# A change to a kernel

A Trainium2 kernel in raw Bass. Each change is traced through the code before it is run; then its result is given, and at the end why.

## The inputs

From the reference program:

~~~python
D_MODEL = 1024
BATCH = 1
SEQ = 512
DEPTH = 1
N_HEADS = 8
HEAD_DIM = 64
V_DIM = 2 * HEAD_DIM
ROPE_THETA = 10000.0
Q_BLOCK = 128
SSM_GROUP = 16
SSM_GROUPS = 32
SSM_WIDTH = SSM_GROUP * SSM_GROUPS
SSM_STATE = 64
DT_MIN = 0.001
DT_MAX = 0.1
D_FF = 2816
CONV_WIDTH = 3
EPS = 1e-6
QK_COLS = N_HEADS * 2 * HEAD_DIM
V_COLS = N_HEADS * V_DIM
GATE_COLS = 2 * D_MODEL
IN_COLS = 2 * QK_COLS + V_COLS + SSM_WIDTH + GATE_COLS
N_ATTN_HEADS = 8
ATTN_WIDTH = N_ATTN_HEADS * HEAD_DIM
DILATED_PATTERNS = ((128, 1), (512, 4), (2048, 16))
SPAN = 128
MAX_DILATION = 16
PAD_MULT = MAX_DILATION * SPAN
LRU_WIDTH = D_MODEL // 2
N_LRU_BLOCKS = 8
LRU_BLOCK = LRU_WIDTH // N_LRU_BLOCKS
CONV_WIDTH_2 = 4
LRU_C = 8.0
MIX_WIDTH = ATTN_WIDTH + LRU_WIDTH
IN_WIDTH = 3 * ATTN_WIDTH + 2 * LRU_WIDTH
D_FF_2 = 4 * D_MODEL
NORM_EPS = 1e-6
_drawn_inputs = setup_inputs
def setup_inputs(seed=0):
    out = dict(first_inputs(seed))
    for name, value in second_inputs(seed + 1).items():
        if name != "x":
            out[name + "_2"] = value
    return out
def setup_inputs(seed=0):
    import zlib
    import numpy as np
    out = dict(_drawn_inputs(seed))
    spreads = {}
    factors = {'q_norm_gain': 4.401,
     'k_norm_gain': 5.575,
     'lambda_q1': 64.0,
     'subln_gain': 3.762,
     'ssm_a_re': 64.0,
     'ssm_a_im': 32.296,
     'ssm_log_dt': 34.336,
     'ssm_b_re': 45.744,
     'ssm_b_im': 46.008,
     'ssm_c_re': 45.88,
     'ssm_c_im': 45.752,
     'b_glu': 49.986,
     'norm2_gain': 3.644,
     'conv_b': 3.052,
     'b_rgate_2': 64.0,
     'b_igate_2': 64.0,
     'mix_norm_pre_2': 7.285,
     'mix_norm_post_2': 8.0,
     'mlp_norm_pre_2': 8.0,
     'mlp_norm_post_2': 8.0,
     'conv_b_2': 8.0}
    for name, (base, spread) in spreads.items():
        noise = np.random.default_rng([zlib.crc32(name.encode()), seed]).standard_normal(out[name].shape)
        drawn = base * np.exp(spread * noise) if base else spread * noise
        out[name] = __import__('jax').numpy.asarray(drawn.astype(out[name].dtype))
    for name, factor in factors.items():
        out[name] = (out[name] * factor).astype(out[name].dtype)
    return out
~~~

## The kernel

This version passes the check below. Parts that the changes do not touch are left out, as marked.

~~~python
from contextlib import ExitStack
import concourse.bass as bass
from concourse import mybir
P = 128
T = 512
D = 1024
KT = D // P
HEADS = 8
QB = T // P
FF1 = 2816 // P
FF2 = 4096 // P
SSM_T = 512 // P
LANE_T = 2048 // P
# ... lines 14 to 16 left out
STEP = 8
NCH = T // STEP
GRP = 16
# ... lines 20 to 22 left out
RING = 4
# ... lines 24 to 29 left out
AX = mybir.AxisListType
C_ID, C_ONES, C_BLK, C_ROT, C_MULT, C_EPS, C_EPS64, C_HPI = 0, 128, 256, 384, 512, 1024, 1025, 1026
N_CONST = 1028
M_ID, M_TRI, M_UNI = 0, 128, 256
# ... lines 34 to 45 left out
def ffn_order(tiles):
    n = len(chunks_of(tiles))
    out = [("up", 0)]
    for c in range(1, n):
        out += [("up", c), ("down", c - 1)]
# ... lines 51 to 59 stand in the diff
        u += [(s, i) for i in range(a, b) for s in ("fgate", "fval")] if kind == "up" else \
            [("down", c, m) for m in range(KT)]
# ... lines 62 to 70 left out
UNITS = unit_order()
UNIT = {name: n for n, name in enumerate(UNITS)}
TILE = {}
# ... lines 74 to 81 left out
        TILE[_n] = _o
        _o += 1
    TILES_AFTER.append(_o)
SPLIT = {}
# ... lines 86 to 88 left out
    SPLIT[_n] = _o
    _o += _w
GR_AT = [[], [0], [1], [], [2, 3]]
SRC = {}
_o = 0
for _n, _w in (("norm1", 8), ("s", 4), ("mix", 8), ("norm2", 8), ("act", FF1), ("norm3", 8), ("rec", 4),
               ("act2", FF2)):
    SRC[_n] = _o
# ... lines 97 to 108 stand in the diff
        if 0 <= g < HEADS:
            x.append(("vt", g))
# ... lines 111 to 141 left out
XUSE, YUSE, SUSE = ({name: n for n, name in enumerate(names)} for names in aux_order())
def build(nc, weights, x_dram, consts, rope, masks, params, ssm_b, ssm_c, lru_w, out):
    with ExitStack() as ctx:
        def sb(name, shape, dt=F32, scope=ctx):
            return scope.enter_context(nc.sbuf_tensor(name, shape, dt))
        def sem(name):
            return ctx.enter_context(nc.semaphore(name))
# ... lines 149 to 151 left out
        x_hi = sb("x_hi", [P, KT, T], F32R)
        x_lo = sb("x_lo", [P, KT, T], F32R)
# ... lines 154 to 156 left out
        hid = sb("hid", [P, KT, T])
        pairs = sb("pairs", [P, 4, T])
        nrm, sqr = pairs[:, 0:2], pairs[:, 2:4]
# ... lines 160 to 162 left out
        with ExitStack() as first:
            gates = sb("gates", [P, 16, T], scope=first)
            y5 = sb("y5", [P, SSM_T, T], scope=first)
            with ExitStack() as s:
                gt = sb("gt", [P, 2, LANE_T, STEP + 1, GRP], scope=s)
                toep = sb("toep", [P, 2 * LANE_T, P], scope=s)
# ... lines 169 to 171 left out
                m16 = sb("m16", [P, GRP], scope=s)
                skip = sb("skip", [P, SSM_T, GRP], scope=s)
            with ExitStack() as s:
                rtab = sb("rtab", [P, 2, T], scope=s)
                kq_raw = sb("kq_raw", [P, 2, T], scope=s)
                kq_rs = sb("kq_rs", [P, 3, T], scope=s)
                rope_a = sb("rope_a", [P, 2, T], scope=s)
# ... lines 179 to 184 stand in the diff
                pt = sb("pt", [P, QB, T], scope=s)
                soft = sb("soft", [P, 2, 8], scope=s)
# ... lines 187 to 216 left out
        b_in = gates[:, 12:14, :].rearrange("p a t -> p (a t)").rearrange("p (s r m) -> p s r m", r=2, m=P)
        c_in = gates[:, 14:16, :]
        u_rows = pairs[:].rearrange("p a t -> p (a t)").rearrange("p (g c) -> p g c", c=NCH)
        mag_t = gates[:, 14:16, :].rearrange("p a t -> p (a t)").rearrange("p (n c) -> p n c", c=NCH)
# ... lines 221 to 227 stand in the diff
        toep_flat = toep[:].rearrange("p g m -> p (g m)")
# ... lines 229 to 238 stand in the diff
        def psum(name, shape):
            return ctx.enter_context(nc.psum_tensor(name, shape, F32))
        pg = [psum(f"pg{b}", [P, T]) for b in range(2)]
        px, py = psum("px", [P, T]), psum("py", [P, T])
        ps = [psum(f"ps{b}", [P, 2, T]) for b in range(2)]
        w_landed = [sem(f"w_landed{s}") for s in range(RING)]
        hi_done, lo_done = sem("hi_done"), sem("lo_done")
        tile_done = sem("tile_done")
        pg_free = [sem(f"pg_free{b}") for b in range(2)]
        px_full, px_free = sem("px_full"), sem("px_free")
        py_full, py_free = sem("py_full"), sem("py_free")
        ps_full, ps_free = sem("ps_full"), [sem(f"ps_free{b}") for b in range(2)]
        src_done, xhi_done, xlo_done = sem("src_done"), sem("xhi_done"), sem("xlo_done")
        x_landed = [sem(f"x_landed{n}") for n in range(4)]
        m_landed = sem("m_landed")
        c_landed, p_landed, s_landed, r_landed, l_landed, x2_landed = (
            sem(n) for n in ("c_landed", "p_landed", "s_landed", "r_landed", "l_landed", "x2_landed"))
        stored = sem("stored")
        sq_done, sq_read, rstd_ready = sem("sq_done"), sem("sq_read"), sem("rstd_ready")
        sq5_read, gained = sem("sq5_read"), sem("gained")
# ... lines 259 to 265 stand in the diff
        rs_k, rs_q, rs_o = sem("rs_k"), sem("rs_q"), sem("rs_o")
        cnv_act, silu_done, res_done, fin_done = sem("cnv_act"), sem("silu_done"), sem("res_done"), sem("fin_done")
        fin_mul, fin_pool = sem("fin_mul"), sem("fin_pool")
        xc_act, xc_done, la_done, tt_dve, tt_act, lru_h = (sem(n) for n in ("xc_act", "xc_done", "la_done", "tt_dve", "tt_act", "lru_h"))
        pv2_hi, cnv_done, gelu2_done, acc_done = sem("pv2_hi"), sem("cnv_done"), sem("gelu2_done"), sem("acc_done")
        ident = cst[:, C_ID:C_ID + P]
# ... lines 272 to 274 left out
        mult = cst[:, C_MULT:C_MULT + T]
        ident_b = msk[:, M_ID:M_ID + P]
        def par(name, i=0):
            a, w = PARAMS[name]
            return prm[:, a + i:a + i + 1]
        def pars(name):
            a, w = PARAMS[name]
            return prm[:, a:a + w]
        def cc(i):
            return cst[:, i:i + 1]
        def evacuated(eng, name):
            eng.wait_ge(pg_free[TILE[name] % 2], TILE[name] // 2 + 1)
        def px_read(eng, name):
            eng.wait_ge(px_free, XUSE[name] + 1)
        def py_read(eng, name):
            eng.wait_ge(py_free, YUSE[name] + 1)
        def ps_read(eng, name):
            eng.wait_ge(ps_free[SUSE[name] % 2], SUSE[name] // 2 + 1)
        def ps_ready(eng, name):
            eng.wait_ge(ps_full, SUSE[name] + 1)
            return ps[SUSE[name] % 2]
        block = ctx.enter_context(nc.Block())
        @block.sync
        def _(sp):
# ... lines 299 to 304 left out
            sp.dma_start(prm[:], params).then_inc(p_landed, 16)
            weights_to(1)
            sp.dma_start(msk_raw, masks).then_inc(m_landed, 16)
            sp.dma_start(b_in[:], ssm_b).then_inc(s_landed, 16)
            sp.dma_start(c_in[:], ssm_c).then_inc(s_landed, 16)
            weights_to(2)
            weights_to(3)
            def next_weights(u):
                sp.wait_ge(lo_done, u + 1 - RING)
                sp.dma_start(w_raw[:, u % RING], weights[u].rearrange("p (k m) -> p k m", k=KT))\
                    .then_inc(w_landed[u % RING], 16)
            for u in range(RING, 2 * RING):
                next_weights(u)
            for t in range(SSM_T):
                evacuated(sp, ("u", t))
                sp.dma_start(u_dram.rearrange("g i s c -> (g i) (s c)")[P * t:P * t + P], hid[:, t]).then_inc(u_out, 16)
                if t < 3:
                    next_weights(2 * RING + t)
            sp.wait_ge(u_out, 16 * SSM_T)
# ... lines 324 to 330 stand in the diff
            sp.wait_ge(toep_zero, 1)
            sp.wait_ge(k_out, 16)
# ... lines 333 to 351 stand in the diff
                        .then_inc(w_landed[s], 16)
            for u in range(full * RING, len(UNITS)):
                next_weights(u)
            for k in range(KT):
                sp.wait_ge(fin_pool if k % 2 else fin_done, k // 2 + 1)
                sp.dma_start(out[:, k], hid[:, k]).then_inc(stored, 16)
            sp.wait_ge(stored, 16 * KT)
        @block.gpsimd
        def _(pool):
            def lo(u, s):
                pool.wait_ge(hi_done, u + 1)
                pool.tensor_tensor(w_lo[:, s], w_raw[:, s], w_hi[:, s].bitcast(F32), ALU.subtract)\
# ... lines 364 to 370 stand in the diff
                for v in range(first, inner * RING):
                    lo(v, v % RING)
                with pool.Fori(inner, outer) as r:
                    for s in range(RING):
# ... lines 375 to 377 left out
            pool.wait_ge(lo_done, SSM_LO[1])
# ... lines 379 to 381 left out
            for m in range(1, KT, 2):
                pool.wait_ge(fin_mul, m + 1)
                pool.tensor_tensor(hid[:, m], hid[:, m], acc[:, m], ALU.add).then_inc(fin_pool, 1)
        @block.tensor
        def _(pe):
            def tile(u, o, xh, xl, first_split=None, ks=range(KT), off=0, ahead_of=None):
                s, bank = u % RING, pg[o % 2]
                pe.wait_ge(lo_done, u + 1)
                if o >= 2:
                    pe.wait_ge(pg_free[o % 2], o // 2)
                ks = list(ks)
                for n, k in enumerate(ks):
                    if ahead_of is not None:
                        ahead_of(k)
                    if first_split is not None:
                        pe.wait_ge(xlo_done, first_split + n + 1)
                    wh, wl = w_hi[:, s, off + k, :], w_lo[:, s, off + k, :]
                    pe.matmul(bank[:], wh, xh(k), start=n == 0, stop=False)
                    pe.matmul(bank[:], wh, xl(k), start=False, stop=False)
                    last = pe.matmul(bank[:], wl, xh(k), start=False, stop=n == len(ks) - 1)
                last.then_inc(tile_done, 1)
            def named(name, xh, xl, **kw):
                tile(UNIT[name], TILE[name], xh, xl, **kw)
            def model(t_hi, t_lo):
                return (lambda k: t_hi[:, k]), (lambda k: t_lo[:, k])
# ... lines 407 to 413 left out
            def s_use(name):
                n = SUSE[name]
                if n >= 2:
                    pe.wait_ge(ps_free[n % 2], n // 2)
                return ps[n % 2]
# ... lines 419 to 442 left out
            def flat(bank):
                return bank[:].rearrange("p a t -> p (a t)")
            def into_turns(half):
                for r in range(2):
                    bank = flat(s_use((("er", half), r)))
                    pe.wait_ge(e_made, r + 1)
                    for n in range(LANE_T // 2):
                        last = pe.transpose(bank[:, P * n:P * n + P], e_lane[:, r, LANE_T // 2 * half + n, :], ident)
                    last.then_inc(ps_full, 1)
            def chunk_inputs():
                ps_read(pe, (("er", 1), 0))
                ps_read(pe, (("er", 1), 1))
                pe.wait_ge(u_in, 16 * STEP)
                for r in range(2):
                    bank = flat(s_use(("e", r)))
                    for n in range(LANE_T):
                        for h in range(2):
                            last = pe.matmul(bank[64 * h:64 * h + 64, NCH * n:NCH * n + NCH],
                                             e_sb[:, r, n, 64 * h:64 * h + 64], u_rows[:, 2 * n + h, :], start=True, stop=True)
                    last.then_inc(ps_full, 1)
            def kernels():
                x_use("kt")
                pe.wait_ge(g_made, 1)
                for t in range(SSM_T):
                    for r in range(2):
                        for q in range(4):
                            n = 4 * t + q
# ... lines 470 to 493 stand in the diff
                    input_turns()
            for g in range(16):
                named(("gate", g), XH, XL)
                for step in after_gate.get(g, ()):
                    step()
            def scores(h, i):
                bank, w = s_use(("s", h, i)), P * (i + 1)
# ... lines 501 to 504 left out
                for c in range(2):
                    last = pe.matmul(bank[:, c, P * i:w], ident_b, msk[:, M_TRI:M_TRI + P], start=False, stop=True)
                last.then_inc(ps_full, 1)
            def turn(h, i):
                bank = s_use(("t", h, i))
                pe.wait_ge(combed, 4 * h + i + 1)
                for j in range(i + 1):
                    last = pe.transpose(bank[:, 0, P * j:P * j + P], pa[:, i % 2, P * j:P * j + P], ident)
                last.then_inc(ps_full, 1)
            def kq_sums(h, name, n):
                x_use(("ssq_" + name, h))
                evacuated(pe, (name, h))
                pe.matmul(px[:], block_ones, kq_sq[n], start=True, stop=True).then_inc(px_full, 1)
# ... lines 518 to 525 stand in the diff
                if h < HEADS:
                    named(("k", h), XH, XL)
                if attends:
                    x_use(("vt", g))
                    evacuated(pe, ("v", g))
                    for j in range(QB):
                        last = pe.transpose(px[:, P * j:P * j + P], v_raw[:, P * j:P * j + P], ident)
# ... lines 533 to 540 stand in the diff
                    ps_read(pe, ("t", h - 2, 2))
                    ps_read(pe, ("t", h - 2, 3))
                    for j in range(QB):
                        last = pe.matmul(py[:, P * j:T], vv[:, h % 2, j, :], pt[:, j, P * j:T],
                                         start=j == 0, stop=j == QB - 1)
                    last.then_inc(py_full, 1)
# ... lines 547 to 553 stand in the diff
                if h < HEADS:
                    kq_sums(h, "k", 0)
# ... lines 556 to 562 left out
                if h < HEADS:
# ... lines 564 to 577 stand in the diff
            for m in range(KT):
                named(("out", m), MH, ML, first_split=SPLIT["mix"] if m == 0 else None)
            statistic(2)
            def ffn(tiles, ups, down, split_in, split_act, hi, lo_, stat_n):
                order = ffn_order(tiles)
                for kind, c in order:
# ... lines 584 to 590 left out
                    else:
                        for m in range(KT):
                            named((down, c, m), lambda k: hi[:, c % 2, k], lambda k: lo_[:, c % 2, k], ks=range(b - a),
                                  first_split=SPLIT[split_act] + a if m == 0 else None)
# ... lines 595 to 685 left out
        def _(act):
            sent = {}
            def put(ins, s):
                ins.then_inc(s, 1)
                sent[s.name] = sent.get(s.name, 0) + 1
                return sent[s.name]
# ... lines 692 to 699 left out
            def ahead(name):
                hi(UNIT[name] + RING - 1)
            def done(name):
                act.wait_ge(tile_done, TILE[name] + 1)
                return pg[TILE[name] % 2][:]
            def free(ins, name):
                ins.then_inc(pg_free[TILE[name] % 2], 1)
# ... lines 707 to 710 left out
            def split_hi(group, k, dst, src):
                act.wait_ge(src_done, SRC[group] + k + 1)
                put(act.activation(dst, src, ACT.Copy), xhi_done)
# ... lines 714 to 721 left out
            def ln_and_exp():
                act.preload_act_table_set("natural_log_exp_and_others")
# ... lines 724 to 754 left out
            for t in range(SSM_T):
# ... lines 756 to 760 left out
                if t == 0:
                    for r in range(2):
                        act.activation(b_lane[:, r], ps_ready(act, ("bt", r))[:, 0, :], ACT.Copy)\
                            .then_inc(ps_free[SUSE[("bt", r)] % 2], 1)
            def gate(g):
                ahead(("gate", g))
                free(act.activation(gates[:, g], done(("gate", g)), ACT.Sigmoid), ("gate", g))
            for g in range(16):
                if g == 14:
                    act.wait_ge(scanned, 1)
                gate(g)
                if g in (2, 3):
                    for r in range(2):
                        use = (("er", g - 2), r)
# ... lines 775 to 794 stand in the diff
                for c in range(2):
                    kw = {"accum_out": sums[:, i % 2, 2 + c:3 + c]} if sums is not None else {}
                    ins = act.activation(dst[:, c, 0:w], bank[:, c, 0:w], ACT.Exp, bias=negmax[:, i % 2, c:c + 1], **kw)
                    ins.then_inc(ps_free[SUSE[use] % 2] if c else act_c, 1)
# ... lines 799 to 802 left out
            def turned(h, i):
                w = P * (i + 1)
                bank = ps_ready(act, ("t", h, i))
                act.activation(pt[:, 0:i + 1, P * i:w], bank[:, 0, 0:w].rearrange("p (j q) -> p j q", q=P), ACT.Copy)\
                    .then_inc(ps_free[SUSE[("t", h, i)] % 2], 1)
# ... lines 808 to 814 left out
            def head_root(use, n, eps, scale, ready):
                px_ready(use)
                act.activation(kq_rs[:, n], px[:], ACT.Ln, bias=cc(eps), scale=scale).then_inc(px_free, 1)
                px_read(act, use)
                put(act.activation(kq_rs[:, n], kq_rs[:, n], ACT.Exp, scale=-0.5), ready)
            def glu(m):
# ... lines 821 to 829 stand in the diff
                attends = 0 <= g < HEADS
                if h < HEADS:
                    kq_out(h, "k", 0, "kg")
                if attends:
                    px_ready(("vt", g))
                    act.activation(vv[:, g % 2], px[:].rearrange("p (j d) -> p j d", d=P), ACT.Copy).then_inc(px_free, 1)
                    exps1(g, 0)
# ... lines 837 to 847 stand in the diff
                    act.activation(hid[:, h - 2], py[:], ACT.Copy).then_inc(py_free, 1)
# ... lines 849 to 858 stand in the diff
                    head_root(("ssq_k", h), 0, C_EPS, 1.0 / 64, rs_k)
# ... lines 860 to 866 left out
                if h < HEADS:
                    ahead(("v", h))
# ... lines 869 to 880 stand in the diff
                put(act.activation(x_hi[:, h], hid[:, h], ACT.Copy), xhi_done)
            for m in range(KT):
                ahead(("attn", m))
                if m == 2:
                    act.wait_ge(xlo_done, SPLIT["o"] + KT)
                    act.dma_start(hid[:], x_dram).then_inc(x2_landed, 16)
# ... lines 887 to 894 left out
            for kind, c in order:
                a, b = chunks_of(FF1)[c]
                if kind == "up":
                    if c >= 2:
                        act.wait_ge(tile_done, TILE[("down", c - 2, KT - 1)] + 1)
# ... lines 900 to 1024 left out
        def _(dve):
            sent = {}
            def put(ins, s):
                ins.then_inc(s, 1)
                sent[s.name] = sent.get(s.name, 0) + 1
                dve.wait_ge(s, sent[s.name])
            def link(ins):
                put(ins, dve_c)
            def done(name):
                dve.wait_ge(tile_done, TILE[name] + 1)
                return pg[TILE[name] % 2][:]
            def free(ins, name):
                ins.then_inc(pg_free[TILE[name] % 2], 1)
                evacuated(dve, name)
            def tt_(out_, a, b, op=ALU.mult):
                return dve.tensor_tensor(out_, a, b, op)
# ... lines 1041 to 1044 left out
            def split_lo(n, dst, src, hi_):
                dve.wait_ge(xhi_done, n + 1)
                put(tt_(dst, src, hi_.bitcast(F32), ALU.subtract), xlo_done)
# ... lines 1048 to 1108 left out
            def lo(u):
                dve.wait_ge(hi_done, u + 1)
                tt_(w_lo[:, u % RING], w_raw[:, u % RING], w_hi[:, u % RING].bitcast(F32), ALU.subtract).then_inc(lo_done, 1)
            def times(dst, t0, a, b, c, d, op):
                tt_(dst, a, b)
                link(tt_(t0, c, d))
                return tt_(dst, dst, t0, op)
# ... lines 1116 to 1138 left out
            def powers(i, d):
                return pw[:, i, 0:d].rearrange("p d (n o) -> p n d o", o=1).broadcast_to([P, LANE_T, d, GRP])
            def spread(a, d):
                return a.rearrange("p n (o c) -> p n o c", o=1).broadcast_to([P, LANE_T, d, GRP])
# ... lines 1143 to 1147 left out
            for r in range(2):
                last = tt_(b_eff[:, r], b_wide[:, r, :, 0], b_wide[:, r, :, 1], ALU.add)
# ... lines 1150 to 1154 left out
            dve.wait_ge(lo_done, SSM_LO[0])
# ... lines 1156 to 1164 left out
            for r in range(2):
                last = tt_(c_raw[:, r], c_wide[:, r, :, 0], c_wide[:, r, :, 1], ALU.add)
            link(last)
            tt_(c_eff[:, 0], c_raw[:, 0], scalar(L_CR))
            tt_(c_t[:, 0], c_raw[:, 1], scalar(L_CI))
            tt_(c_eff[:, 1], c_raw[:, 0], scalar(L_CI))
# ... lines 1171 to 1179 stand in the diff
            dve.memset(turn_t[:, 0, :, 0:1], 1.0)
            link(dve.memset(turn_t[:, 1, :, 0:1], 0.0))
            for k in range(6):
                n = 1 << k
                def at_n(i):
                    return lane[:, i, :].rearrange("p (t o) -> p t o", o=1).broadcast_to([P, LANE_T, n])
                old_c, old_s = turn_t[:, 0, :, 0:n], turn_t[:, 1, :, 0:n]
                new_c, new_s = turn_t[:, 0, :, n:2 * n], turn_t[:, 1, :, n:2 * n]
                t0 = gt_flat[:, 0:LANE_T * n].rearrange("p (t n) -> p t n", n=n)
                t1 = gt_flat[:, T:T + LANE_T * n].rearrange("p (t n) -> p t n", n=n)
                tt_(new_c, old_c, at_n(pc))
                tt_(t0, old_s, at_n(pn))
                tt_(new_s, old_s, at_n(pc))
                link(tt_(t1, old_c, at_n(pn)))
                tt_(new_c, new_c, t0, ALU.subtract)
                link(tt_(new_s, new_s, t1, ALU.add))
                if k < 5:
# ... lines 1197 to 1203 stand in the diff
            link(dve.tensor_copy(mag_t, lane[:, L_M8, :].rearrange("p (n o) -> p n o", o=1).broadcast_to([P, LANE_T, NCH])))
            link(dve.memset(mag_t[:, :, 0:1], 0.0))
            def lanes(bank):
# ... lines 1207 to 1210 left out
            tt_(vz[:, 0], in_re, co)
            tt_(v_m[:, 1], in_re, si).then_inc(ps_free[0], 1)
            tt_(vz[:, 1], in_im, co)
# ... lines 1214 to 1250 stand in the diff
            link(ts(lam_t[:, 6:7], par("subln"), 1.0 - LAM_INIT, ALU.mult))
            dve.wait_ge(lane_act, 4)
# ... lines 1253 to 1259 left out
            link(stt(lcf[:, 4], lcf[:, 4], 1.0, lcf[:, 2], ALU.add, ALU.mult))
            link(ts(lcf[:, 5], pars("lru"), -1.0, ALU.mult, 0.0, ALU.max))
# ... lines 1262 to 1269 stand in the diff
            def combine(h, i):
                w, s = P * (i + 1), soft[:, i % 2]
                ps_read(dve, ("s", h, i))
# ... lines 1273 to 1279 left out
            def turned(h, i):
                w = P * (i + 1)
                bank = ps_ready(dve, ("t", h, i))
                dve.tensor_copy(pt[:, 0:i + 1, P * i:w], bank[:, 0, 0:w].rearrange("p (j q) -> p j q", q=P))\
                    .then_inc(ps_free[SUSE[("t", h, i)] % 2], 1)
                ps_read(dve, ("t", h, i))
            def rope_step(h, name, n, ready, dst):
# ... lines 1287 to 1289 left out
                tt_(rope_a[:, 1], py[:], rtab[:, 1]).then_inc(py_free, 1)
                py_read(dve, ("rot_" + name, h))
# ... lines 1292 to 1297 stand in the diff
                attends = 0 <= g < HEADS
                if attends:
                    maximum(("s", g, 0), P, 0, soft)
                    maximum(("s", g, 1), 2 * P, 1, soft)
# ... lines 1302 to 1335 stand in the diff
                if m < KT:
                    free(tt_(nrm[:, m % 2], done(("attn", m)), gates[:, m]), ("attn", m))
                    evacuated(dve, ("attn", m))
# ... lines 1339 to 1347 left out
            def lo_after(name):
                u = UNIT[name] + RING - 1
                dve.wait_ge(hi_done, u + 1)
                tt_(w_lo[:, u % RING], w_raw[:, u % RING], w_hi[:, u % RING].bitcast(F32), ALU.subtract).then_inc(lo_done, 1)
# ... lines 1352 to 1605 left out
~~~

## The check

Each version is built for the chip and then run in the instruction-level simulator with its race detector on. The run must end, and the outputs must be finite and agree with the reference within bounds. A version can fail by a data race, a semaphore race, a deadlock, NaN or inf, wrong values, a read of memory that it has not written, or a refusal by the build. The simulator fills memory that was never written with NaN and refuses most reads of bytes that still belong to an earlier tile.

## Change 1, to the kernel above

~~~diff
--- before.py
+++ after.py
@@ -51,9 +51,10 @@
     return out + [("down", n - 1)]
 def unit_order():
     u = [("u", t) for t in range(SSM_T)] + [("gate", g) for g in range(16)]
+    u += [("glu", n) for n in range(2)]
     for h in range(HEADS):
         u += [("k", h), ("q", h), ("v", h)]
-    u += [("glu", n) for n in range(2)] + [("ssm", n) for n in range(4)]
+    u += [("ssm", n) for n in range(4)]
     u += [("attn", m) for m in range(KT)] + [("out", m) for m in range(KT)]
     for kind, c in ffn_order(FF1):
         a, b = chunks_of(FF1)[c]
@@ -97,12 +98,12 @@
     _o += _w
 (L_DT, L_Z, L_TH, L_N, L_R, L_MAG, L_TANH, L_S, L_C, L_SIN, L_CM1, L_COS, L_NR, L_NI, L_CR, L_CI,
  L_T1, L_T2, L_T3, L_C2, L_S2, L_C4, L_S4, L_M8) = range(24)
-SSM_LO = (7, 23)
+SSM_LO = (7, 25)
 VECTOR_LO = (UNIT[("fgate", 0)] + RING - 1, UNIT[("down", len(chunks_of(FF1)) - 1, KT - 1)] + RING)
 PI_1, PI_2, PI_3 = 6.28125, 0.0019350051879882812, 3.0199159795074593e-07
 def aux_order():
     x, y, s = [("stat", 1), "lam", "kt"], [], []
-    for name in ("bt", ("er", 0), ("er", 1), "e", "y"):
+    for name in ("bt", ("er", 0), ("er", 1), "e", ("y", 0), ("y", 1), "yt"):
         s += [(name, 0), (name, 1)]
     for h in range(HEADS + 2):
         g = h - 1
@@ -179,6 +180,9 @@
                 kk = sb("kk", [P, 2, T], scope=s)
                 qq = sb("qq", [P, 2, T], scope=s)
                 v_raw = sb("v_raw", [P, T], scope=s)
+                with ExitStack() as s2:
+                    g_hi = sb("g_hi", [P, SSM_T, T], F32R, scope=s2)
+                    g_lo = sb("g_lo", [P, SSM_T, T], F32R, scope=s2)
                 vv = sb("vv", [P, 2, QB, P], scope=s)
                 pr = sb("pr", [P, 2, 2, T], scope=s)
                 pa = sb("pa", [P, 2, T], scope=s)
@@ -221,7 +225,6 @@
         b_lane = hid[:, 4:6, :]
         c_eff = hid[:, 6, :].rearrange("p (r n c) -> p r n c", r=2, c=GRP)
         b_eff = hid[:, 7, :].rearrange("p (r n c) -> p r n c", r=2, c=GRP)
-        y_rows = hid[:, 4:8, :].rearrange("p a t -> p (a t)").rearrange("p (g c) -> p g c", c=NCH)
         turn_t = y5[:].rearrange("p a t -> p (a t)").rearrange("p (r n c) -> p r n c", r=2, c=NCH)
         e_lane = toep[:].rearrange("p (r n) m -> p r n m", r=2)
         gt_flat = gt[:].rearrange("p r n d c -> p (r n d c)")
@@ -229,10 +232,13 @@
         e_flat = e_sb[:].rearrange("p r n m -> p (r n m)")
         vz = e_flat[:, 0:2 * LANE_T * NCH].rearrange("p (r n c) -> p r n c", r=2, c=NCH)
         v_m = e_flat[:, 2 * LANE_T * NCH:4 * LANE_T * NCH].rearrange("p (r n c) -> p r n c", r=2, c=NCH)
+        y_tok = [a.rearrange("p (t s m) -> p t s m", t=2, s=STEP) for a in
+                 (hid[0:NCH, 4:8, :].rearrange("p a t -> p (a t)"), e_flat[0:NCH, 0:2 * LANE_T * NCH])]
+        states_t = turn_t
         kt = rstd[:].rearrange("p (s m) -> p s m", m=P)
         msk_raw = gates[:, 0:2, :].rearrange("p a t -> p (a t)")[:, 0:N_MASK]
         kq_sq = [sqr[:, 0], sqr[:, 1], nrm[:, 0]]
-        u_dram, y_dram = (nc.dram_tensor(n, (2 * LANE_T, GRP, STEP, NCH), F32).ap() for n in ("u_dram", "y_dram"))
+        u_dram = nc.dram_tensor("u_dram", (2 * LANE_T, GRP, STEP, NCH), F32).ap()
         k_dram = nc.dram_tensor("k_dram", (2 * LANE_T, GRP, P), F32).ap()
         def mix(m):
             return gates[:, 8 + m]
@@ -259,7 +265,7 @@
         lane_act, lane_dve, lam_dve = sem("lane_act"), sem("lane_dve"), sem("lam_dve")
         e_made, g_made, scanned, states, toep_zero, kt_made = (
             sem(n) for n in ("e_made", "g_made", "scanned", "states", "toep_zero", "kt_made"))
-        u_out, u_in, k_out, k_in, y_out, y_in = (sem(n) for n in ("u_out", "u_in", "k_out", "k_in", "y_out", "y_in"))
+        u_out, u_in, k_out, k_in = (sem(n) for n in ("u_out", "u_in", "k_out", "k_in"))
         gelu_done = sem("gelu_done")
         act_c, dve_c = sem("act_c"), sem("dve_c")
         roped, maxed, combed, o_sq, o_done = (sem(n) for n in ("roped", "maxed", "combed", "o_sq", "o_done"))
@@ -324,7 +330,7 @@
             for r in range(STEP):
                 sp.dma_start(u_rows[GRP * r:GRP * r + GRP], u_dram[:, :, STEP - 1 - r, :].rearrange("g i c -> i g c"))\
                     .then_inc(u_in, 16)
-            for u in range(2 * RING + 3, 20):
+            for u in range(2 * RING + 3, 16):
                 next_weights(u)
             sp.wait_ge(kt_made, 1)
             sp.dma_start(k_dram.rearrange("(s j) i m -> (j i) s m", j=STEP), kt).then_inc(k_out, 16)
@@ -333,19 +339,8 @@
             for r in range(STEP):
                 sp.dma_start(toep[GRP * r:GRP * r + GRP, :, GRP * (STEP - 1 - r):P],
                              k_dram[:, :, 0:GRP * (r + 1)].rearrange("g i m -> i g m")).then_inc(k_in, 16)
-            for u in (20, 21):
-                next_weights(u)
-            ps_read(sp, ("y", 0))
-            ps_read(sp, ("y", 1))
-            for r in range(STEP):
-                sp.dma_start(y_dram[:, :, r, :].rearrange("g i c -> i g c"), y_rows[GRP * r:GRP * r + GRP]).then_inc(y_out, 16)
-            sp.wait_ge(y_out, 16 * STEP)
-            for t in range(SSM_T):
-                sp.dma_start(hid[:, t], y_dram.rearrange("g i s c -> (g i) (s c)")[P * t:P * t + P]).then_inc(y_in, 16)
-            for u in range(22, 24):
-                next_weights(u)
             full = len(UNITS) // RING
-            with sp.Fori(24 // RING, full) as r:
+            with sp.Fori(16 // RING, full) as r:
                 for s in range(RING):
                     sp.wait_ge(lo_done, r * RING + (s + 1 - RING))
                     sp.dma_start(w_raw[:, s], weights[r * RING + s].rearrange("p (k m) -> p k m", k=KT))\
@@ -364,7 +359,8 @@
                     .then_inc(lo_done, 1)
             for v in range(SSM_LO[0]):
                 lo(v, v % RING)
-            pool.wait_ge(g_made, 1)
+            ps_read(pool, (("er", 1), 0))
+            ps_read(pool, (("er", 1), 1))
             pool.memset(toep[:], 0.0).then_inc(toep_zero, 1)
             def lo_range(first, end):
                 inner, outer = -(-first // RING), end // RING
@@ -470,24 +466,35 @@
                             last = pe.matmul(px[32 * q:32 * q + 32, P * t:P * t + P], b_lane[:, r, 32 * n:32 * n + 32],
                                              gt[:, r, n, 0:STEP, :].rearrange("p d c -> p (d c)"), start=r == 0, stop=r == 1)
                 last.then_inc(px_full, 1)
-            def chunk_outputs():
-                banks = [flat(s_use(("y", h))) for h in range(2)]
+            def chunk_outputs(half):
+                banks = [flat(s_use((("y", half), h))) for h in range(2)]
                 pe.wait_ge(states, 1)
                 pe.wait_ge(k_in, 16 * STEP)
-                for n in range(LANE_T):
+                for n in range(LANE_T // 2):
+                    m = LANE_T // 2 * half + n
                     for h in range(2):
-                        pe.matmul(banks[h][:, NCH * n:NCH * n + NCH], toep[:, 2 * n + h, :], u_rows[:, 2 * n + h, :],
+                        pe.matmul(banks[h][0:NCH, P * n:P * n + P], u_rows[:, 2 * m + h, :], toep[:, 2 * m + h, :],
                                   start=True, stop=False)
                     for r in range(2):
                         for h in range(2):
                             rows = slice(64 * h, 64 * h + 64)
-                            last = pe.matmul(banks[h][:, NCH * n + 1:NCH * n + NCH],
-                                             gt[rows, r, n, 1:STEP + 1, :].rearrange("p d c -> p (d c)"),
-                                             v_m[rows, r, n, 0:NCH - 1], start=False, stop=r == 1)
-                            if n == LANE_T - 1 and r == 1:
+                            last = pe.matmul(banks[h][0:NCH, P * n:P * n + P], states_t[rows, r, m, :],
+                                             gt[rows, r, m, 1:STEP + 1, :].rearrange("p d c -> p (d c)"),
+                                             start=False, stop=r == 1)
+                            if n == LANE_T // 2 - 1 and r == 1:
                                 last.then_inc(ps_full, 1)
-            after_gate = {2: [lambda: into_turns(0)], 3: [lambda: into_turns(1)], 4: [chunk_inputs], 11: [kernels],
-                          13: [chunk_outputs]}
+            def output_turns(half):
+                bank = s_use(("yt", half))
+                ps_read(pe, (("y", half), 0))
+                ps_read(pe, (("y", half), 1))
+                for t in range(2):
+                    for step in range(STEP):
+                        last = pe.transpose(bank[:, t, NCH * step:NCH * step + NCH], y_tok[half][:, t, step, :],
+                                            ident[0:NCH, 0:NCH])
+                last.then_inc(ps_full, 1)
+            after_gate = {2: [lambda: into_turns(0)], 3: [lambda: into_turns(1)], 4: [chunk_inputs], 6: [kernels],
+                          12: [lambda: chunk_outputs(0), lambda: chunk_outputs(1)],
+                          13: [lambda: output_turns(0), lambda: output_turns(1)]}
             for t in range(SSM_T):
                 named(("u", t), XH, XL, first_split=SPLIT["norm1"] if t == 0 else None)
                 if t == 0:
@@ -518,8 +525,14 @@
                 y_use(("rot_" + name, h))
                 pe.matmul(py[:], rotate, kq_raw[:, n], start=True, stop=True).then_inc(py_full, 1)
             def glu(m):
-                tile(UNIT[("glu", m // 2)], TILE[("glu", m)], XH, XL, first_split=SPLIT["g"] if m == 0 else None,
+                tile(UNIT[("glu", m // 2)], TILE[("glu", m)], *model(g_hi, g_lo), first_split=SPLIT["g"] if m == 0 else None,
                      ks=range(4), off=4 * (m % 2))
+            def ssm(n):
+                for m in (2 * n, 2 * n + 1):
+                    tile(UNIT[("ssm", n)], TILE[("ssm", m)], lambda k: x_hi[:, 4 + k], lambda k: x_lo[:, 4 + k],
+                         first_split=SPLIT["s"] if m == 0 else None, ks=range(4), off=4 * (m % 2))
+            for m in range(SSM_T):
+                glu(m)
             for h in range(HEADS + 2):
                 g = h - 1
                 attends = 0 <= g < HEADS
@@ -533,8 +546,10 @@
                     last.then_inc(px_full, 1)
                     scores(g, 0)
                     scores(g, 1)
+                if h == HEADS:
+                    ssm(0)
                 if h == HEADS + 1:
-                    glu(2)
+                    ssm(2)
                 if h >= 2:
                     y_use(("pv", h - 2))
                     px_read(pe, ("vt", h - 2))
@@ -547,7 +562,7 @@
                 if h < HEADS:
                     named(("q", h), XH, XL)
                 if h == HEADS + 1:
-                    glu(3)
+                    ssm(3)
                 if attends:
                     turn(g, 0)
                     turn(g, 1)
@@ -564,14 +579,10 @@
                     named(("v", h), XH, XL)
                     kq_sums(h, "q", 1)
                 if h == HEADS:
-                    glu(0)
-                    glu(1)
+                    ssm(1)
                 if attends:
                     turn(g, 2)
                     turn(g, 3)
-            for m in range(KT):
-                tile(UNIT[("ssm", m // 2)], TILE[("ssm", m)], lambda k: x_hi[:, 4 + k], lambda k: x_lo[:, 4 + k],
-                     first_split=SPLIT["s"] if m == 0 else None, ks=range(4), off=4 * (m % 2))
             for m in range(KT):
                 named(("attn", m), XH, XL, first_split=SPLIT["o"] if m == 0 else None)
             MH, ML = model(mix_hi, mix_lo)
@@ -775,20 +786,33 @@
                         act.activation(e_sb[:, r, LANE_T // 2 * (g - 2):LANE_T // 2 * (g - 1), :].rearrange("p n m -> p (n m)"),
                                        ps_ready(act, use)[:].rearrange("p a t -> p (a t)"), ACT.Copy)\
                             .then_inc(ps_free[SUSE[use] % 2], 1)
-                if g == 11:
+                if g == 6:
                     px_ready("kt")
                     act.activation(rstd[:], px[:], ACT.Copy).then_inc(px_free, 1)
+                if g == 12:
+                    for half in range(2):
+                        for h in range(2):
+                            use = (("y", half), h)
+                            bank = ps_ready(act, use)
+                            for t in range(2):
+                                ins = act.activation(
+                                    y_tok[half][:, t].rearrange("p s (q h c) -> p h q s c", h=2, c=GRP)[:, h],
+                                    bank[0:NCH, t, :].rearrange("p (q s c) -> p q s c", s=STEP, c=GRP), ACT.Copy)
+                            ins.then_inc(ps_free[SUSE[use] % 2], 1)
                 if g == 13:
-                    for h in range(2):
-                        bank = ps_ready(act, ("y", h))[:].rearrange("p a t -> p (a t)")
-                        act.activation(y_rows.rearrange("p (n h) c -> p h n c", h=2)[:, h],
-                                       bank.rearrange("p (n c) -> p n c", c=NCH), ACT.Copy)\
-                            .then_inc(ps_free[SUSE[("y", h)] % 2], 1)
+                    for half in range(2):
+                        use = ("yt", half)
+                        bank = ps_ready(act, use)
+                        for t in range(2):
+                            ins = act.activation(y5[:, 2 * half + t].rearrange("p (c s) -> p s c", s=STEP),
+                                                 bank[:, t].rearrange("p (s c) -> p s c", c=NCH), ACT.Gelu_apprx_tanh)
+                        ins.then_inc(ps_free[SUSE[use] % 2], 1)
+                if g == 14:
+                    ps_read(act, ("yt", 0))
+                    ps_read(act, ("yt", 1))
+                    for t in range(SSM_T):
+                        put(act.activation(g_hi[:, t], y5[:, t], ACT.Copy), xhi_done)
             act.dma_start(rtab[:], rope).then_inc(r_landed, 16)
-            act.wait_ge(y_in, 16 * SSM_T)
-            for t in range(SSM_T):
-                put(act.activation(y5[:, t].rearrange("p (c s) -> p s c", s=STEP), hid[:, t].rearrange("p (s c) -> p s c", c=NCH),
-                                   ACT.Gelu_apprx_tanh), gelu_done)
             def exps(use, dst, w, i, negmax, sums):
                 act.wait_ge(maxed, EXPS[use] + 1)
                 bank = ps_ready(act, use)
@@ -821,9 +845,9 @@
                 if m % 2 == 0:
                     ahead(("glu", m // 2))
                 a = done(("glu", m))
-                if m >= 2:
-                    act.wait_ge(src_done, SRC["s"] + m - 1)
-                free(act.activation(sqr[:, m % 2], a, ACT.Sigmoid, bias=par("b_glu", m)), ("glu", m))
+                free(act.activation(hid[:, m], a, ACT.Sigmoid, bias=par("b_glu", m)), ("glu", m))
+            for m in range(SSM_T):
+                glu(m)
             ln_and_exp()
             for h in range(HEADS + 2):
                 g = h - 1
@@ -837,11 +861,11 @@
                     exps1(g, 1)
                 if h == HEADS:
                     act.wait_ge(tile_done, TILE[("v", HEADS - 1)] + 1)
-                    for t in range(SSM_T):
-                        act.wait_ge(gelu_done, t + 1)
-                        put(act.activation(x_hi[:, t], y5[:, t], ACT.Copy), xhi_done)
+                    for m in range(SSM_T):
+                        split_hi("s", m, x_hi[:, 4 + m], y5[:, m])
+                    ahead(("ssm", 0))
                 if h == HEADS + 1:
-                    glu(2)
+                    ahead(("ssm", 2))
                 if h >= 2:
                     py_ready(("pv", h - 2))
                     put(act.activation(kq_sq[2], py[:], ACT.Square), o_sq)
@@ -849,10 +873,7 @@
                 if h < HEADS:
                     kq_out(h, "q", 1, "qg")
                 if h == HEADS + 1:
-                    glu(3)
-                    for m in range(SSM_T):
-                        split_hi("s", m, x_hi[:, 4 + m], y5[:, m])
-                    ln_and_exp()
+                    ahead(("ssm", 3))
                 if attends:
                     turned(g, 0)
                 if h < HEADS:
@@ -869,12 +890,9 @@
                     free(act.activation(v_raw[:], done(("v", h)), ACT.Copy), ("v", h))
                     head_root(("ssq_q", h), 1, C_EPS64, 1.0, rs_q)
                 if h == HEADS:
-                    glu(0)
-                    glu(1)
+                    ahead(("ssm", 1))
                 if attends:
                     turned(g, 2)
-            for n in range(4):
-                ahead(("ssm", n))
             act.wait_ge(tile_done, TILE[("ssm", KT - 1)] + 1)
             for h in range(HEADS):
                 act.wait_ge(o_done, h + 1)
@@ -1171,9 +1189,24 @@
             link(tt_(c_t[:, 1], c_raw[:, 1], scalar(L_CR)))
             tt_(c_eff[:, 0], c_eff[:, 0], c_t[:, 0], ALU.subtract)
             link(stt(c_eff[:, 1], c_eff[:, 1], -1.0, c_t[:, 1], ALU.mult, ALU.subtract))
+            lo(9)
+            for half in range(2):
+                lanes_of = slice(LANE_T // 2 * half, LANE_T // 2 * (half + 1))
+                g_re, g_im = gt[:, 0, lanes_of], gt[:, 1, lanes_of]
+                g_t = y5[:].rearrange("p a t -> p (a t)")[:, 0:LANE_T // 2 * (STEP + 1) * GRP]\
+                    .rearrange("p (n d c) -> p n d c", d=STEP + 1, c=GRP)
+                w_re, w_im = (powers(r, STEP + 1)[:, lanes_of] for r in range(2))
+                c_re, c_im = (spread(c_eff[:, r], STEP + 1)[:, lanes_of] for r in range(2))
+                link(times(g_re, g_t, w_re, c_re, w_im, c_im, ALU.add))
+                last = times(g_im, g_t, w_re, c_im, w_im, c_re, ALU.subtract)
+                if half == 0:
+                    link(last)
+                    lo(10)
+                else:
+                    put(last, g_made)
+            lo(11)
             square_of(L_COS, L_SIN, L_C2, L_S2)
             square_of(L_C2, L_S2, L_C4, L_S4)
-            lo(9)
             square_of(L_C4, L_S4, L_T1, L_T2)
             pc, pn = L_T1, L_T2
             spare = [(L_C2, L_S2), (L_C4, L_S4)]
@@ -1197,7 +1230,12 @@
                     square_of(pc, pn, *spare[k % 2])
                     pc, pn = spare[k % 2]
                 if k == 4:
-                    lo(10)
+                    lo(12)
+            link(dve.tensor_reduce(m16[:], ident.rearrange("p (j c) -> p c j", c=GRP), AX.X, ALU.add))
+            link(tt_(skip[:], m16[:].rearrange("p (o c) -> p o c", o=1).broadcast_to([P, SSM_T, GRP]),
+                     pars("ssm_d").rearrange("p (s o) -> p s o", o=1).broadcast_to([P, SSM_T, GRP])))
+            px_read(dve, "kt")
+            put(tt_(kt[:, :, 0:GRP], kt[:, :, 0:GRP], skip[:], ALU.add), kt_made)
             link(tt_(L(L_M8), L(L_MAG), L(L_MAG)))
             link(tt_(L(L_M8), L(L_M8), L(L_M8)))
             link(tt_(L(L_M8), L(L_M8), L(L_M8)))
@@ -1214,37 +1252,24 @@
             tt_(v_m[:, 0], in_im, si).then_inc(ps_free[1], 1)
             ps_read(dve, ("e", 0))
             ps_read(dve, ("e", 1))
-            lo(11)
+            lo(13)
             tt_(vz[:, 0], vz[:, 0], v_m[:, 0], ALU.add)
             link(tt_(vz[:, 1], vz[:, 1], v_m[:, 1], ALU.subtract))
             for r in range(2):
                 flow = vz[:, r].rearrange("p n c -> p (n c)")
                 last = dve.tensor_tensor_scan(flow, mag_t.rearrange("p n c -> p (n c)"), flow, 0.0, ALU.mult, ALU.add)
             put(last, scanned)
-            lo(12)
+            lo(14)
             tt_(v_m[:, 0], vz[:, 0], co)
             link(tt_(v_m[:, 1], vz[:, 1], co))
             tt_(vz[:, 0], vz[:, 0], si)
             link(tt_(vz[:, 1], vz[:, 1], si))
-            tt_(v_m[:, 0], v_m[:, 0], vz[:, 1], ALU.subtract)
-            put(tt_(v_m[:, 1], v_m[:, 1], vz[:, 0], ALU.add), states)
-            lo(13)
-            g_re, g_im = gt[:, 0], gt[:, 1]
-            g_t = toep_flat[:, 0:LANE_T * (STEP + 1) * GRP].rearrange("p (n d c) -> p n d c", n=LANE_T, c=GRP)
-            ps_read(dve, (("er", 1), 0))
-            ps_read(dve, (("er", 1), 1))
-            link(times(g_re, g_t, powers(0, STEP + 1), spread(c_eff[:, 0], STEP + 1), powers(1, STEP + 1),
-                       spread(c_eff[:, 1], STEP + 1), ALU.add))
-            lo(14)
-            put(times(g_im, g_t, powers(0, STEP + 1), spread(c_eff[:, 1], STEP + 1), powers(1, STEP + 1),
-                      spread(c_eff[:, 0], STEP + 1), ALU.subtract), g_made)
-            lo(15)
-            link(dve.tensor_reduce(m16[:], ident.rearrange("p (j c) -> p c j", c=GRP), AX.X, ALU.add))
-            link(tt_(skip[:], m16[:].rearrange("p (o c) -> p o c", o=1).broadcast_to([P, SSM_T, GRP]),
-                     pars("ssm_d").rearrange("p (s o) -> p s o", o=1).broadcast_to([P, SSM_T, GRP])))
-            px_read(dve, "kt")
-            put(tt_(kt[:, :, 0:GRP], kt[:, :, 0:GRP], skip[:], ALU.add), kt_made)
-            lo(16)
+            dve.memset(states_t[:, 0, :, 0:1], 0.0)
+            link(dve.memset(states_t[:, 1, :, 0:1], 0.0))
+            tt_(states_t[:, 0, :, 1:NCH], v_m[:, 0, :, 0:NCH - 1], vz[:, 1, :, 0:NCH - 1], ALU.subtract)
+            put(tt_(states_t[:, 1, :, 1:NCH], v_m[:, 1, :, 0:NCH - 1], vz[:, 0, :, 0:NCH - 1], ALU.add), states)
+            for u in range(15, 17):
+                lo(u)
             px_read(dve, "lam")
             link(tt_(lam_t[:, 4:5], lam_t[:, 3:4], lam_t[:, 2:3], ALU.subtract))
             link(ts(lam_t[:, 5:6], lam_t[:, 4:5], -LAM_INIT, ALU.add))
@@ -1262,8 +1287,15 @@
             link(stt(lcf[:, 5], lcf[:, 4], 2.0, lcf[:, 5], ALU.mult, ALU.add))
             link(ts(lcf[:, 6], lcf[:, 5], 8.0, ALU.mult))
             link(ts(lcf[:, 7], lcf[:, 5], -8.0, ALU.mult))
-            for u in range(17, SSM_LO[1]):
+            for u in range(17, 20):
                 lo(u)
+            for t in range(SSM_T):
+                split_lo(SPLIT["g"] + t, g_lo[:, t], y5[:, t], g_hi[:, t])
+            for u in range(20, SSM_LO[1]):
+                lo(u)
+            for m in range(SSM_T):
+                evacuated(dve, ("glu", m))
+                put(tt_(y5[:, m], y5[:, m], hid[:, m]), src_done)
             def maximum(use, w, i, s):
                 bank = ps_ready(dve, use)
                 put(dve.tensor_reduce(s[:, i % 2, 0:2], bank[:, :, 0:w], AX.X, ALU.max, negate=True), maxed)
@@ -1292,6 +1324,9 @@
                 link(tt_(rope_a[:, 0], rope_a[:, 0], rope_a[:, 1], ALU.add))
                 dve.wait_ge(ready, h + 1)
                 put(tt_(dst[:, h % 2], rope_a[:, 0], kq_rs[:, n]), roped)
+            def ssm_out(n):
+                for m in (2 * n, 2 * n + 1):
+                    free(tt_(mix(m), done(("ssm", m)), gates[:, 8 + m]), ("ssm", m))
             dve.wait_ge(r_landed, 16)
             for h in range(HEADS + 2):
                 g = h - 1
@@ -1302,34 +1337,33 @@
                     combine(g, 0)
                     combine(g, 1)
                 if h == HEADS:
-                    for t in range(SSM_T):
-                        split_lo(SPLIT["g"] + t, x_lo[:, t], y5[:, t], x_hi[:, t])
-                if h == HEADS + 1:
-                    for m in range(SSM_T):
-                        evacuated(dve, ("glu", m))
-                        put(tt_(y5[:, m], y5[:, m], sqr[:, m % 2]), src_done)
                     for m in range(SSM_T):
                         split_lo(SPLIT["s"] + m, x_lo[:, 4 + m], y5[:, m], x_hi[:, 4 + m])
+                    ssm_out(0)
+                if h == HEADS + 1:
+                    ssm_out(2)
                 if attends:
                     turned(g, 1)
                 if h >= 2:
                     py_read(dve, ("pv", h - 2))
                     dve.wait_ge(rs_o, h - 1)
                     put(stt(hid[:, h - 2], hid[:, h - 2], lam_t[:, 6:7], kq_rs[:, 2]), o_done)
+                if h == HEADS + 1:
+                    ssm_out(3)
                 if attends:
                     maximum(("s", g, 2), 3 * P, 2, soft)
                     maximum(("s", g, 3), 4 * P, 3, soft)
                 if h < HEADS:
                     rope_step(h, "k", 0, rs_k, kk)
                 if attends:
+                    if h == HEADS:
+                        ssm_out(1)
                     combine(g, 2)
                     combine(g, 3)
                 if h < HEADS:
                     rope_step(h, "q", 1, rs_q, qq)
                 if attends:
                     turned(g, 3)
-            for m in range(KT):
-                free(tt_(mix(m), done(("ssm", m)), gates[:, 8 + m]), ("ssm", m))
             for h in range(HEADS):
                 split_lo(SPLIT["o"] + h, x_lo[:, h], hid[:, h], x_hi[:, h])
             for m in range(KT + 1):
~~~

### Trace

1. The diff, in order.
   - Unit order: `glu` units move to 20 and 21, before `("k", 0)`. `SSM_LO` becomes (7, 25). The ps uses become `("y",0)`, `("y",1)`, `"yt"`, two entries each.
   - SBUF: `g_hi` and `g_lo`, [P, 4, T] F32R, in an inner scope closed before `vv`.
   - Views: `y_rows` goes, `y_tok` comes (hid[0:64, 4:8] and part of `e_flat`), and `states_t = turn_t` (y5).
   - DRAM and semaphores: `y_dram`, `y_out` and `y_in` go.
   - SP: weight loop ends at 16, Fori starts at 4, and the y round trip is removed.
   - Pool: the toep memset waits for both `er` 1 banks instead of `g_made`.
   - PE: `chunk_outputs(half)` with swapped operands, `output_turns`, `kernels` after gate 6, `glu` before the heads, `ssm` spread over h = 8 and 9.
   - ACT: evacuations at g = 6, 12 and 13, the copies into `g_hi` at g = 14; sigmoid into hid.
   - DVE: `gt` is computed before the turn table, temporary in y5; `kt` sum moved up; `states_t` built; lo indices renumbered; glu products and `ssm_out` placed anew.

2. Inner scope bytes. In the second scope, rtab 4, kq_raw 4, kq_rs 6, rope_a 4, kk 4, qq 4 and v_raw 2 KiB make 28 KiB. So `g_hi` is at 28 to 36 KiB and `g_lo` at 36 to 44, measured from the scope's base if tensors are laid in order. After closing, vv, pr, pa and pt (4 + 8 + 4 + 8 KiB) cover them, so the peak does not rise. Are the g tiles overwritten while PE still reads them? ACT runs `glu(m)` for m = 0..3 before its head loop, each behind `done(("glu", m))`, so vv and pr are written after the reads. DVE runs `evacuated(dve, ("glu", m))` before `combine`. Closed.

3. The same bytes earlier. The first scope has gt at 2·16·9·16·4 = 18 KiB, then toep at 16 KiB, so `g_hi` falls on toep's tail and on what follows. ACT writes `g_hi` only after `ps_read(act, ("yt", 0))` and `ps_read(act, ("yt", 1))`. Those follow the transposes, which follow the matmuls that read toep and gt. The DMA into `rtab` comes later on the ACT queue. Closed.

4. New output shape. `banks[h][0:NCH, P*n:P*n+P]` is [64, 128], from stationary `u_rows[:, 2m+h, :]` (128 × 64) and moving toep (128 × 128). n = 0..7 fills 1024 columns, so four n per 2 KiB bank. Does `start=True` at n = 1 ruin n = 0? The Trainium skill's PSUM page says a first matmul clears the bits of its whole bank in the written quadrants but no data. Column n = 0 has had its last addition by then. Closed.

5. Layout of `y_tok`. ACT reads `(q s c)` = 4·8·16 = 512 and writes `s (q h c)`. Channel 128·(2·half + t) + 32q + 16h + c equals 16·(2m + h) + c for m = 8·half + 4t + q. The transpose of [64, 128] with `ident[0:NCH, 0:NCH]` gives [128, 64] at 64·step, and y5 receives it as `(c s)`. The indices agree.

6. States. `states_t[..., 1:NCH]` takes `v_m[..., 0:NCH-1]` minus or plus vz, column 0 is zero, and this matches the old shifted write. The rotation reads are linked before the overwrite of turn_t. Closed.

7. DVE order around gt. The new block stands right after `c_eff`: it computes `g_re, g_im = gt[:, 0, lanes_of], gt[:, 1, lanes_of]` for half 0 and half 1, and ends with `put(last, g_made)`. Its temporary `g_t` is y5[0:1152]. Turn table entries go into y5 only after this put, so that overlap is ordered.

8. What follows on DVE: `lo(11)`, two `square_of`, a third, and the turn loop. The loop's scratch lines are unchanged: `t0 = gt_flat[:, 0:LANE_T * n]`, `t1 = gt_flat[:, T:T + LANE_T * n]`. `gt_flat` is `gt[:].rearrange("p r n d c -> p (r n d c)")`, still the whole of gt. Does the loop write over finished gt?
   - k = 0, n = 1: t0 is words 0..15, t1 words 512..527.
   - k = 3, n = 8: 0..127 and 512..639.
   - k = 5, n = 32: 0..511 and 512..1023.
   One lane of `gt[:, 0]` is 9·16 = 144 words, so words 0..1023 are lanes 0 to 6 and 16 words of lane 7 of the real part. In the old order this scratch use came before gt was computed. Now it comes after, and no printed line restores gt.

9. Who reads those words? `kernels` does `pe.wait_ge(g_made, 1)` and then reads `gt[:, r, n, 0:STEP, :]` for n = 4t + q = 0..15, now after gate 6. Is there another order between this read and the t0 writes? Gate 6 is unit 4 + 6 = 10 and needs lo_done 11, which `lo(10)` gives between the two halves. So PE may enter `kernels` as soon as `g_made` rises.
   On the DVE side, the printed waits after g_made are `lo(11)` and `lo(12)`, on hi_done 12 and 13. ACT reaches those with `ahead` at gates 4 and 5 (units 8 and 9 plus 3), before the kernels' result. DVE first meets the kernels in `px_read(dve, "kt")`, after all six turns. Nothing on the PE side waits for the turn loop before `kernels` either. The reads and the writes are unordered both ways.

10. Could the other reader save it? `chunk_outputs` waits `states`, which is after the loop, so its reads are ordered but meet overwritten words for lanes 0 to 6. Those would be wrong finite values even if the kernels won the race.

11. Remaining places, for a stop that comes earlier. SP's weights 11 to 15 need lo_done up to 12, given by `lo(11)` before kt_made. `lo(16)` needs hi 16, sent at gate 9. `lo(24)` needs hi 24, sent in ACT `glu(2)` before its `done`. glu 0 and 1 need g_lo, split before `lo(20)`. No cycle appears. The place of the `lane_act` increments is left out. Toep's memset waits for the er evacuations, which cover the transposes of `e_lane`. Closed so far as printed.

12. Weighing. Step 9 is a write by VectorE against reads by TensorE of the same SBUF words, with no semaphore chain between them on any schedule. Step 10 is a value fault from the same cause, met later. The race detector should report first: the turn loop's `t0` and `t1` writes against the `gt` reads in `kernels`. The forecast is a data race, with wrong values as the second possibility.

Verdict before the run: it fails with a data race (chance of passing: 3 in 100).

### Result

The version failed with a data race.

~~~text
RaceCondition: Single-core race (core 0)
READ(gt) without proper synchronization with prior op WRITE(gt) which is DVE instruction #130, but this READ is only synchronized with DVE instructions through #110.
Prior Instruction I-9758 : DVE TensorTensor out=[dt.float32@gt_set:[[4608, 128], [1, 16]]] in=[dt.float32@y5_set+1024:[[2048, 128], [64, 16]], dt.float32@lane_set+272:[[384, 128], [1, 16]]] op=AluOpType.mult 
Current Instruction I-703 :  PE Matmult wait:S[g_made]>=1 out=[dt.float32@px_set:[[512, 32], [1, 128]]] in=[dt.float32@gt_set:[[4608, 128], [1, 128]], dt.float32@hid_set+2048:[[4096, 128], [1, 32]]] start_tensor_calc=True stop_tensor_calc=False tile_size=(128, 32) tile_position=(0, 0) 
~~~

## Trying a fix

Steps 8 and 9 found this fault. DVE instruction #130 multiplies `old_s` by `at_n(pn)` into `t0`, written to `gt` at n = 1; PE instruction I-703 in `kernels`, behind `g_made`, is ordered only through #110. The turn loop needs scratch outside finished `gt`: `c_in`.

~~~diff
--- before.py
+++ after.py
@@ -1219,6 +1219,6 @@
                 old_c, old_s = turn_t[:, 0, :, 0:n], turn_t[:, 1, :, 0:n]
                 new_c, new_s = turn_t[:, 0, :, n:2 * n], turn_t[:, 1, :, n:2 * n]
-                t0 = gt_flat[:, 0:LANE_T * n].rearrange("p (t n) -> p t n", n=n)
-                t1 = gt_flat[:, T:T + LANE_T * n].rearrange("p (t n) -> p t n", n=n)
+                t0 = c_in[:, 0, 0:LANE_T * n].rearrange("p (t n) -> p t n", n=n)
+                t1 = c_in[:, 1, 0:LANE_T * n].rearrange("p (t n) -> p t n", n=n)
                 tt_(new_c, old_c, at_n(pc))
                 tt_(t0, old_s, at_n(pn))
~~~

The loop no longer writes `gt`, so both the race and the overwritten lanes go. At n = 32 each temporary fills one 512-word row of `gates[:, 14:16]`. The C input is likely spent once `c_raw` is linked, `mag_t` is written there only after the loop, and ACT reaches gate 14 after `scanned`. The risk is a left-out reader of `c_in`, or a second fault in the moved buffers and waits. Chance of passing: 69 in 100.

The patched version passed the check.

The run confirms that scratch in `c_in`, likely spent by then, removes the race and brings no other fault the check finds; the patched version was not run on a chip. The patch cures the fault: finished `gt` is no longer overwritten. It adds no wait, since `mag_t` already reuses `gates[:, 14:16]` after the loop and ACT already waits for `scanned` before gate 14. It gives up no part of the change, and no other printed place needs mending.

## Why change 1 failed

The rule, from code and message, is that a semaphore covers only work up to its increment. Before the change, the loop ran before `gt` was filled, and `g_made` came after both, so the scratch views of `gt_flat` did no harm.

A chip would be harmed too: by the code, k = 5 overwrites words 0 to 1023, and `chunk_outputs` reads most of them (d = 1 to 8 of lanes 0 to 6) later, whichever side wins.

The trace in hindsight. The forecast was right. Step 8 decided it by asking what `gt_flat` scratch meets once `gt` is filled earlier; step 9 found that no wait of PE before `kernels` reaches DVE work later than `g_made`. Steps 8 and 9 hold when recounted. Step 3 leans on left-out lines: `g_hi` and `g_lo` also cover a tensor after toep that is not printed. Step 6 rests on the unprinted `co` and `si`. The pass of the patched version settles those doubts, and the cycle search of step 11, for the simulator. The value fault of step 10 was never reported in a run; the patched version lacks it, since `t0` and `t1` no longer touch `gt`.

To carry over. When a change computes a buffer and signals it earlier, list every later write through other views of that buffer, scratch included, and check that each was moved to other memory, comes before the buffer is filled, or waits for the last read of the finished values.
